# A change to a kernel

A Trainium2 kernel in Tile. Each change is traced through the code before it is run; then its result is given, and at the end why.

## The inputs

From the reference program:

~~~python
D_MODEL = 1024
BATCH = 1
SEQ = 1024
DEPTH = 1
DEC_BATCH = 8
DEC_SEQ = 8
PAST_LEN = 8192
PAGE_SIZE = 128
POOL_WINDOWS = (2, 4, 8, 16)
N_POOL_GROUPS = 4
D_POOL = D_MODEL
POOL_GROUP = D_POOL // N_POOL_GROUPS
POOL_BUF = 15
N_HEADS = 8
HEAD_K = D_MODEL // N_HEADS
HEAD_V = D_MODEL // N_HEADS
D_QK = N_HEADS * HEAD_K
D_V = N_HEADS * HEAD_V
D_CONV_CH = 2 * D_QK + D_V
CONV_W = 4
CHUNK = 64
N_BRANCH = 2
D_IN = 2 * D_POOL + 2 * D_QK + 2 * D_V + 2 * N_HEADS + N_BRANCH * D_MODEL
DEEPNORM_ALPHA = (2 * DEPTH) ** 0.25
DEEPNORM_BETA = (8 * DEPTH) ** -0.25
LN_EPS = 1e-5
RMS_EPS = 1e-6
L2_EPS = 1e-6
kernel_name = 'pool_gdn_gated_hybrid_step'
_first_inputs = setup_inputs
_narrow_inputs = setup_inputs
~~~

The reference program's inputs, by name, type and shape:

~~~text
x_prompt: float32 [1, 1024, 1024]
x_sample: float32 [8, 8, 1024]
state_pool: float32 [1, 8, 15, 1024]
state_conv: float32 [1, 8, 3, 3072]
state_delta: float32 [1, 8, 8, 128, 128]
c_prompt: float32 [1, 1024]
c_sample: float32 [8, 1024]
w_ada: float32 [1, 1024, 3072]
b_ada: float32 [1, 3072]
w_in: float32 [1, 1024, 8208]
conv_w: float32 [1, 4, 3072]
a_log: float32 [1, 8]
dt_bias: float32 [1, 8]
head_norm_w: float32 [1, 128]
pool_w: float32 [1, 4, 256, 256]
pool_scale: float32 [1, 1024]
p_a: float32 [1, 1024, 1024]
p_b: float32 [1, 1024, 1024]
w_out: float32 [1, 1024, 1024]
ln_g: float32 [1, 1024]
ln_b: float32 [1, 1024]
~~~

## The kernel

This version passes the check below. Parts that the changes do not touch are left out, as marked.

~~~python
import heapq
from contextlib import ExitStack
import numpy as np
import concourse.bass as bass
import concourse.tile as tile
from concourse import mybir
F32 = mybir.dt.float32
F32R = mybir.dt.float32r
AF = mybir.ActivationFunctionType
ALU = mybir.AluOpType
AX = mybir.AxisListType
PSUM = bass.MemoryType.PSUM
DRAM = bass.MemoryType.DRAM
D = 1024
TP = 1024
NB = 8
TS = 64
T = TP + TS
NH = 8
NK = 8
CHUNKS = [(0, 364), (364, 362), (726, 362)]
WINS = (2, 4, 8, 16)
ALPHA = 2.0 ** 0.25
L2_EPS = 1e-6
RMS_EPS = 1e-6
LN_EPS = 1e-5
EW = 1240
C_ID, C_U, C_EL, C_UB, C_LB = 0, 128, 256, 384, 448
C_S9, C_SBA, C_BS, C_BM, C_MJ, C_GS, C_IC = 512, 524, 540, 548, 556, 560, 688
C_M32 = 748
NCST = 876
# ... lines 32 to 38 left out
    same = (q[:, None] // 8) == (q[None, :] // 8)
# ... lines 40 to 53 left out
def _layout(i):
# ... lines 55 to 80 left out
    o["pb"] = mt(a["p_b"][0])
    o["wout"] = np.ascontiguousarray(
        a["w_out"][0].reshape(4, 2, 128, 2, 512).transpose(3, 0, 2, 1, 4)).reshape(2, 4, 128, 1024)
    o["poolw"] = np.ascontiguousarray(
# ... lines 85 to 99 left out
_OUTS = {"y": (T, D), "o_pool": (8, 128, 135), "o_conv": (24, 128, 27),
         "o_dp": (8, 128, 128), "o_ds": (8, 128, 1024)}
class _Timed:
    def __init__(self, eng, cost, lat, over, k):
        self.eng, self.cost, self.lat, self.over, self.k, self.t = eng, cost, lat, over, k, 0.0
# ... lines 105 to 129 left out
    def __init__(self, nc, k):
        self.nc = nc
        k.there, k.used, k.dma, k.issue = {}, {}, 0.0, 0.0
        mk = lambda eng, cost, lat, over: _Timed(eng, cost, lat, over, k)
        k.tpe = self.tensor = mk(nc.tensor, self.pe, 0.3, 0.0)
        k.tdve = self.vector = mk(nc.vector, self.dve, 0.2, 0.07)
        self.table = None
        k.tact = self.scalar = mk(nc.scalar, self.act, 0.2, 0.09)
        k.tpool = self.gpsimd = mk(nc.gpsimd, self.pool, 0.2, 0.04)
        self.sync = mk(nc.sync, None, 0.0, 0.0)
    @staticmethod
    def pe(name, n, a, kw):
        if name == "transpose":
            return 0.14
        x = a[2] if len(a) > 2 else kw["rhs"]
        c = n / 2190.0 if x.dtype == F32R else max(n / 550.0, 0.07)
        return c / 3 if a[0].shape[0] == 32 else c
    @staticmethod
    def dve(name, n, a, kw):
        if name == "scalar_tensor_tensor":
            return 0.21 + n / 770.0
        if name == "tensor_tensor":
            step = kw["in0"].ap[-1][0]
            return 0.17 + n / (900.0 if step == 1 else 520.0)
        if name == "tensor_scalar":
            return 0.24 + n / 1200.0
        return 0.18 + n / 950.0
    @staticmethod
    def pool(name, n, a, kw):
        return 0.17 + n / 400.0 if "in0" in kw else 0.17 + n / 1050.0
    def act(self, name, n, a, kw):
        f = kw["func"]
        t = 0.2 + n / 1200.0 + (0.1 if isinstance(kw.get("scale"), bass.AP) else 0.0)
        if f not in (AF.Copy, AF.Identity, AF.Square):
            if f != self.table:
                t += 1.28
            self.table = f
        return t
    def __getattr__(self, name):
        return getattr(self.nc, name)
class _K:
    def __init__(self, tc, A, dbg=None):
        self.tc, self.A, self.dbg = tc, A, dbg
        self.nc = _NC(tc.nc, self)
    def t(self, nm, dt=F32, shape=(128, T)):
        return self.X.tile(list(shape), dt, tag="t", name=nm, bufs=self.NT)
    def e(self, nm, shape=(128, EW)):
        self.live["e"] = self.live.get("e", 0) + 1
        return self.X.tile(list(shape), F32, tag="e", name=nm, bufs=self.NE)
    def tcx(self, nm, n=364):
        return self.X.tile([128, self.WC], F32, tag="tc", name=nm, bufs=self.NC)[:, :n]
    def dump(self, key, ap):
        if self.dbg is not None and key in self.dbg:
            self.nc.sync.dma_start(out=self.dbg[key], in_=ap)
    def later(self, steps, fn):
        heapq.heappush(self.todo, (self.now + steps, self.nlate, fn))
        self.nlate += 1
    def store(self, steps, out, in_):
        def go():
            yield min(steps, 1)
            yield from self.on(in_)
            self.nc.sync.dma_start(out=out, in_=in_)
        self.aux(go())
    def due(self):
        while self.todo and self.todo[0][0] <= self.now:
            heapq.heappop(self.todo)[2]()
    def flush(self):
        while self.todo:
            self.now = max(self.now, self.todo[0][0])
            self.tpe.t += 0.15
            self.due()
    def aux(self, gen):
        def step():
            g = next(gen, None)
            if g is not None:
                self.later(g, step)
        self.later(0, step)
    def drive(self, main):
        for w in main:
            if w and not self.todo:
                raise RuntimeError("waits for nothing")
            if w:
                self.now = max(self.now, self.todo[0][0])
                self.tpe.t += 0.15
            else:
                self.now += 1
            self.due()
    def ready(self, name, eng=None):
        t, e = self.there.get(name, (0.0, None))
        return t if e is None or e is eng else t + e.lat
    def on(self, *aps):
        while self.tpe.t < max(self.ready(x.tensor.name) for x in aps):
            yield 1
    def bank(self, tag, *aps):
        ring = self.rings.setdefault(tag, [])
        n = {"c": 2, "m": 2, "o": 1}[tag]
        while True:
            t = [self.ready(x.tensor.name) for x in aps]
            if len(ring) >= n:
                t.append(self.used.get(ring[-n].tensor.name, 0.0))
            if self.tpe.t >= max(t + [0.0]):
                break
            yield 1
        return self.pc(tag) if tag != "m" else self.pm()
    def free(self, lax=0.0):
        key = self.tpe.t + lax, self.nlate
        self.nlate += 1
        heapq.heappush(self.queue, key)
        while self.queue[0] != key or self.tdve.t > self.tpe.t + 1.0:
            yield 1
        heapq.heappop(self.queue)
    def room(self, tag, n, held=0):
        while self.live.get(tag, 0) + n + held > {"e": self.NE, "t": self.NT}[tag]:
            yield 1
    def gone(self, tag, n=1):
        self.live[tag] -= n
    def until(self, *flags):
        while not all(f in self.flags for f in flags):
            yield 2
    def wload(self, src):
        r = self.sb.tile([128, 1024], F32, tag="wr", name="wr", bufs=2)
        self.nc.sync.dma_start(out=r, in_=src)
        return r
    def wsplit(self, r, d=None, pool=None):
        nc = self.nc
        if pool is None:
            h, l = (self.sb.tile([128, 1024], F32R, tag=t, name=t, bufs=2) for t in ("wh", "wl"))
        else:
            h, l = (self.X.tile([128, 1024], F32R, tag=f"{t}{pool}", name=t, bufs=1) for t in ("wh", "wl"))
        def hi(s):
            nc.scalar.activation(out=h[:, s], in_=r[:, s], func=AF.Copy)
        def lo(s):
            nc.gpsimd.tensor_tensor(out=l[:, s], in0=r[:, s], in1=h[:, s].bitcast(F32),
                                    op=ALU.subtract)
        for i in range(4):
            s = slice(256 * i, 256 * i + 256)
            if d is None:
                hi(s)
                lo(s)
            else:
                self.later(d + 8 * i, lambda s=s: hi(s))
                self.later(d + 8 * i + 4, lambda s=s: lo(s))
        return h, l
    def wsrc(self, key):
        a, i = key
        return self.A["wout"][i[0], i[1]] if a == "wo" else self.A[a][i]
    def wnext(self):
        i = self.wi
        self.wi += 1
        for j in (i, i + 1, i + 2):
            if j < len(self.order) and j not in self.wraw:
                self.wraw[j] = self.wload(self.wsrc(self.order[j]))
            if j <= i + 1 and j < len(self.order) and j not in self.wsp:
                self.wsp[j] = self.wsplit(self.wraw[j], 8 if j > i else None)
        w = self.wsp[i]
        self.wsp[i] = self.wraw[i] = None
        return w
    def dense(self, key, acts, evac):
        assert self.order[self.wi] == key, (self.order[self.wi], key)
        wh, wl = self.wnext()
        if callable(evac) and getattr(evac, "late", False):
            evac = evac()
        begin = getattr(evac, "begin", None)
        if begin:
            begin(0)
        for ci, (c0, n) in enumerate(CHUNKS):
            if begin and ci < 2:
                begin(ci + 1)
            if ci == 0 and getattr(evac, "room", None):
                yield from self.room("e", evac.room)
            ps = self.ps.tile([128, 512], F32, tag="d", name="psd", bufs=3)
            i = 0
            for k in range(NK):
                ah, al = acts[k]
                ks = slice(128 * k, 128 * k + 128)
                for w, x in ((wh, ah), (wh, al), (wl, ah)):
                    self.nc.tensor.matmul(ps[:, :n], w[:, ks], x[:, c0:c0 + n],
                                          start=(i == 0), stop=(i == 23))
                    i += 1
                    if i == 24:
                        evac(ci, c0, n, ps)
                    yield 0
    def dense_k(self, key, acts, evac, done=None):
# ... lines 313 to 318 left out
        ps = [self.ps.tile([128, 512], F32, tag="d", name="psd", bufs=3) for _ in CHUNKS]
        for k in range(NK):
            ah, al = acts[k]
            ks = slice(128 * k, 128 * k + 128)
            for ci, (c0, n) in enumerate(CHUNKS):
                for i, (w, x) in enumerate(((wh, ah), (wh, al), (wl, ah))):
# ... lines 325 to 331 left out
    def pm(self, nm="psm"):
        ps = self.ps.tile([128, 512], F32, tag="m", name=nm, bufs=2)
        self.rings.setdefault("m", []).append(ps)
        return ps
    def pc(self, tag):
        ps = self.ps.tile([128, 512], F32, tag=tag, name="ps" + tag, bufs=2 if tag == "c" else 1)
        self.rings.setdefault(tag, []).append(ps)
        return ps
    @staticmethod
    def first_tiles():
        return [(3, 2), (3, 3), (6, 0), (3, 4), (6, 1), (3, 5), (6, 2), (3, 6), (6, 3), (3, 7), (6, 4), (6, 5)]
    @staticmethod
    def gates_with(g):
        x = [(6, 6), (6, 7)] + [(7, m) for m in range(8)]
        return x[2 * g:2 * g + 2]
    @staticmethod
    def seq(*gens):
        for g in gens:
            yield from g
    def split(self, src, hi, lo, eng=None):
        nc = self.nc
        nc.scalar.activation(out=hi, in_=src, func=AF.Copy)
        (eng or nc.vector).tensor_tensor(out=lo, in0=src, in1=hi.bitcast(F32), op=ALU.subtract)
    def acopy(self, o, i):
        self.nc.scalar.activation(out=o, in_=i, func=AF.Copy)
    def vcopy(self, o, i):
        self.nc.vector.tensor_copy(o, i)
    def pool(self, name, nt, ne, ntc, wc=364):
        self.NT, self.NE, self.NC, self.WC = nt, ne, ntc, wc
        return self.tc.tile_pool(name=name, bufs=1, reuse_waits="tile")
    def run(self):
        nc, tc, A = self.nc, self.tc, self.A
        W = self.W = lambda s, m: ("win", s * 8 + m)
        U, ZA, Q, K, V, ZB, GA, GB = range(8)
# ... lines 366 to 376 left out
        self.queue, self.live, self.nh = [], {}, -1
        with ExitStack() as ctx:
            self.sb = ctx.enter_context(tc.tile_pool(name="sb", bufs=1, reuse_waits="tile"))
            self.dr = ctx.enter_context(tc.tile_pool(name="dr", bufs=1, space=DRAM))
            ctx.enter_context(tc.manual_schedule())
            self.setup()
            with ExitStack() as hctx:
                self.H = hctx.enter_context(
                    tc.tile_pool(name="H", bufs=1, reuse_waits="tile", side="right"))
                p0ctx = ExitStack()
                p0 = p0ctx.enter_context(tc.tile_pool(name="p0", bufs=1, space=PSUM, reuse_waits="tile"))
# ... lines 388 to 390 left out
                with self.pool("XB", 11, 5, 0) as self.X:
                    self.start_k(acc)
                    p0ctx.close()
                    self.ps = ctx.enter_context(
                        tc.tile_pool(name="ps", bufs=1, space=PSUM, reuse_waits="tile"))
# ... lines 396 to 402 left out
    def setup(self):
        nc, A, sb = self.nc, self.A, self.sb
        one = lambda nm, shape, dt=F32: sb.tile(shape, dt, tag=nm, name=nm, bufs=1)
# ... lines 406 to 415 left out
        d = lambda nm, shape: self.dr.tile(shape, F32, tag=nm, name=nm, bufs=1)
# ... lines 417 to 435 left out
    def phase0(self, p0):
        nc, A = self.nc, self.A
# ... lines 438 to 446 left out
        acc = [[p0.tile([128, 512], F32, tag=f"a{m}{c}", name=f"a{m}{c}") for c in range(3)]
# ... lines 448 to 451 left out
        def load(j):
            wt[j] = [self.t(f"wada{s}", shape=(128, 4, 256)) for s in range(2)]
            for s in range(2):
                nc.sync.dma_start(out=wt[j][s], in_=A["wada"][j][:, 1024 * s:1024 * s + 1024])
        def loadx(j):
            xt[j] = self.t("xt")
            nc.sync.dma_start(out=xt[j], in_=A["xT"][:, j, :])
        def ada(j):
            ps = p0.tile([128, 512], F32, tag="ada", name="psada")
            for kk in range(2):
                for g in range(4):
                    kt = 2 * g + kk
                    nc.tensor.matmul(ps[32 * g:32 * g + 32, 0:256], sc[:, kt, :],
                                     wt[j][kt // 4][:, kt % 4, :], start=(kk == 0), stop=(kk == 1))
            pt = self.tcx("part", 256)
            self.acopy(pt, ps[:, 0:256])
            return pt
        def modulate(j, pt):
            pf = p0.tile([128, 512], F32, tag="sel", name="pssel")
            for s in range(2):
                nc.tensor.matmul(pf[:, 16 * s:16 * s + 9], pt[:, 128 * s:128 * s + 128],
                                 cst[:, C_S9:C_S9 + 9], start=True, stop=True)
            for s in range(2):
                nc.vector.tensor_scalar(out=mod[:, j, s, :], in0=pf[:, 16 * s:16 * s + 9],
                                        scalar1=self.bada[:, j, s:s + 1], scalar2=float(s),
                                        op0=ALU.add, op1=ALU.add)
            sh, scl = mod[:, j, 0, :], mod[:, j, 1, :]
            hf, x = self.t("hf"), xt[j]
            hi = self.H.tile([128, T], F32R, tag="t", name="hhi", bufs=16)
            lo = self.H.tile([128, T], F32R, tag="t", name="hlo", bufs=16)
            for c0, n in CHUNKS:
                cs, pn = slice(c0, c0 + n), min(c0 + n, TP)
                nc.vector.tensor_scalar(out=hf[:, c0:pn], in0=x[:, c0:pn], scalar1=scl[:, 0:1],
                                        scalar2=sh[:, 0:1], op0=ALU.mult, op1=ALU.add)
                if pn == TP:
                    nc.vector.tensor_tensor(out=v8(hf[:, TP:]), in0=v8(x[:, TP:]), in1=bc(scl[:, 1:9]),
                                            op=ALU.mult)
                    nc.vector.tensor_tensor(out=v8(hf[:, TP:]), in0=v8(hf[:, TP:]), in1=bc(sh[:, 1:9]),
                                            op=ALU.add)
                self.acopy(hi[:, cs], hf[:, cs])
            for c0, n in CHUNKS:
                cs = slice(c0, c0 + n)
                (nc.gpsimd if c0 else nc.vector).tensor_tensor(out=lo[:, cs], in0=hf[:, cs],
                                                               in1=hi[:, cs].bitcast(F32), op=ALU.subtract)
            self.h.append((hi, lo))
        def proj(j, m, c):
            hi, lo = self.h[j]
            ks = slice(128 * j, 128 * j + 128)
            wh, wl = wts[m]
            c0, n = CHUNKS[c]
            for i, (w, x) in enumerate(((wh, hi), (wh, lo), (wl, hi))):
                nc.tensor.matmul(acc[m][c][:, :n], w[:, ks], x[:, c0:c0 + n],
                                 start=(j == 0 and i == 0), stop=(j == 7 and i == 2))
        def weights(i):
            self.wraw[i] = self.wload(self.wsrc(self.order[i]))
        load(0)
        loadx(0)
# ... lines 509 to 548 left out
    def ba_weights(self, r):
        nc = self.nc
        st = self.wbas = self.one("wbas", [128, 352], F32R)
        nc.gpsimd.memset(st[:, 256:352].bitcast(F32), 0.0)
        s3 = st[:, 0:256].rearrange("p (k c) -> p k c", c=32)
        nc.gpsimd.tensor_copy(s3[:, :, 0:16], r)
        nc.gpsimd.tensor_tensor(out=s3[:, :, 16:32], in0=r, in1=s3[:, :, 0:16].bitcast(F32),
                                op=ALU.subtract)
    def start_k(self, acc):
        self.kt = {}
        for m in range(2):
            self.kt[m] = self.t("kt")
            ev = self.conv_evac(8 + m, self.kt[m])()
            for c, (c0, n) in enumerate(CHUNKS):
                ev(c, c0, n, acc[m][c])
    def put_ext(self, ext, halo, ci, c0, n, ps, eng):
        step = halo + 8
        pn = min(c0 + n, TP) - c0
        if pn:
            eng(ext[:, halo + c0:halo + c0 + pn], ps[:, :pn])
        if ci == 2:
            b0 = halo + TP
            eng(ext[:, b0:b0 + 8 * step].rearrange("p (b s) -> p b s", s=step)[:, :, halo:],
                ps[:, pn:n].rearrange("p (b s) -> p b s", s=8))
    def conv_evac(self, mt, dst):
        nc, A = self.nc, self.A
        cut = self.NE == 0
        def start():
            ext, acc = [], []
            w = lambda k: self.convw[:, mt, k:k + 1]
            def ev(ci, c0, n, ps):
                if ci == 0:
                    if cut:
                        ext.extend(self.X.tile([128, 392], F32, tag="ce", name="cext", bufs=4) for _ in CHUNKS)
# ... lines 583 to 588 left out
                pn = min(c0 + n, TP) - c0
                self.acopy(ext[ci][:, 3:3 + pn], ps[:, :pn])
                if ci == 2:
                    self.acopy(ext[2][:, 301:389].rearrange("p (b s) -> p b s", s=11)[:, :, 3:],
                               ps[:, pn:n].rearrange("p (b s) -> p b s", s=8))
                    n = TP + 88 - c0
                elif cut:
                    self.later(3, lambda: nc.gpsimd.tensor_copy(ext[ci + 1][:, 0:3], ext[ci][:, n:n + 3]))
                self.later(3, lambda: conv(ci, c0, n))
            def conv(ci, c0, n):
                if cut:
# ... lines 600 to 604 left out
                def taps():
                    yield from self.on(a)
                    for k in range(1, 4):
                        yield from self.free(0.0)
                        tap(k)
                        yield 1
                    yield from self.on(a)
                    silu(ci, c0, n)
                self.aux(taps())
            def silu(ci, c0, n):
# ... lines 615 to 619 left out
                if ci == 2:
# ... lines 621 to 624 left out
                    st = self.sb.tile([128, 9, 3], F32, tag="cst_", name="cvst", bufs=2)
# ... lines 626 to 635 left out
    def sig_evac(self, x):
        s, m = x
        dst = self.d_ga if s == 6 else self.d_gb
        def start():
            t = self.t("sg")
            def ev(ci, c0, n, ps):
                self.nc.scalar.activation(out=t[:, c0:c0 + n], in_=ps[:, :n], func=AF.Sigmoid)
                if ci == 2:
                    self.store(8, dst[m], t)
            return ev
        start.late = True
        return start
    def sig(self, x):
        return self.dense(self.W(*x), self.h, self.sig_evac(x))
    def act_evac(self, dst, func):
        def ev(ci, c0, n, ps):
            self.nc.scalar.activation(out=dst[:, c0:c0 + n], in_=ps[:, :n], func=func)
        return ev
    def gates(self):
        nc, A, cst = self.nc, self.A, self.cst
# ... lines 656 to 659 left out
        for ci, (c0, n) in enumerate(CHUNKS):
            ps = self.pm()
            for k in range(NK):
                for i, x in enumerate(self.h[k]):
                    nc.tensor.matmul(ps[:, :n], st[:, 32 * k:32 * k + 128], x[:, c0:c0 + n],
                                     start=(k == 0 and i == 0), stop=(k == 7 and i == 1))
            self.acopy(ba[0:32, c0:c0 + n], ps[0:32, :n])
            yield 4
        ps = self.pm()
# ... lines 669 to 678 left out
        nc.vector.tensor_copy(raw[0:64, 8, :], ps[0:64, 128:144])
        g3 = lambda nm: one(nm, [128, 9, 8])
        self.beta, gc, gam, kwf = g3("beta"), g3("gc"), g3("gam"), g3("kwf")
        self.gc, self.gam, self.kwf = gc, gam, kwf
# ... lines 683 to 688 left out
        V = nc.vector
# ... lines 690 to 735 left out
        V.tensor_tensor(out=kwf.rearrange("p c k -> p (c k)"), in0=ps[:, 0:72],
                        in1=gc.rearrange("p c k -> p (c k)"), op=ALU.subtract)
        gl = one("gl", [128, 128])
        nc.scalar.activation(out=gl[:, 0:64], in_=ps[:, 0:64], func=AF.Exp)
# ... lines 740 to 748 left out
    def decay(self, h):
# ... lines 750 to 756 left out
        for c in range(8):
            yield from self.free(0.0)
            s1 = gc[:, c, h:h + 1]
            V.tensor_scalar(out=e2[:, 128 * c:128 * c + 128], in0=gb[:, c, :], scalar1=s1,
                            scalar2=s1, op0=ALU.min, op1=ALU.subtract)
        s1 = gc[0:64, 8, h:h + 1]
        V.tensor_scalar(out=e2[0:64, TP:T], in0=gb[0:64, 8, 0:64], scalar1=s1,
                        scalar2=s1, op0=ALU.min, op1=ALU.subtract)
        self.gone("e")
        yield from self.on(e2)
# ... lines 767 to 776 left out
    def decays(self):
        yield from self.until("gates")
        for h in range(8):
            if h > 1:
                yield from self.until(("kk", h - 2))
            yield from self.decay(h)
    def kk(self, h):
# ... lines 784 to 789 left out
        for q in range(2):
            ps = yield from self.bank("m", kt, e2)
            for c in range(4):
                cs = slice(128 * (4 * q + c), 128 * (4 * q + c) + 128)
                nc.tensor.matmul(ps[:, 128 * c:128 * c + 128], kt[:, cs], kt[:, cs], start=True, stop=True)
            nc.vector.tensor_tensor(out=m[:, 512 * q:512 * q + 512], in0=ps, in1=e2[:, 512 * q:512 * q + 512],
# ... lines 796 to 802 left out
        for half in range(2):
            hs = slice(64 * half, 64 * half + 64)
            self.store(0, self.d_l[half, h].rearrange("c j i -> j c i"), m3[hs, :, hs])
        self.store(0, self.d_mo[h], m3[0:64, :, 64:128])
# ... lines 807 to 821 left out
    def scal(self, b):
        nc = self.nc
        V = nc.vector
        hs = slice(4 * b, 4 * b + 4)
        tmp = self.t("stmp")
        rk2 = tmp[:, 0:36].rearrange("p (c k) -> p c k", k=4)
# ... lines 828 to 846 left out
        for half in range(2):
# ... lines 848 to 852 left out
    def keys(self):
        yield from self.gates()
        self.flags.add("gates")
        for h in range(8):
            self.aux(self.kk(h))
            yield from self.until(("kk", h))
        self.flags.add("keys")
    def inverses(self):
        for b in range(2):
            yield from self.until(("scal", b))
            yield from self.invert(b, 8.0 + 16.0 * b)
# ... lines 864 to 885 left out
        nc, A, cst = self.nc, self.A, self.cst
        for half in range(2):
# ... lines 888 to 907 left out
    def invert(self, b, lax):
        nc = self.nc
        V = nc.vector
        L = self.X.tile([128, 64, 64], F32, tag="L", name="L", bufs=1)
        Tm = self.X.tile([128, 32, 64], F32, tag="T", name="Tm", bufs=1)
        P = self.X.tile([128, 2048], F32, tag="P", name="P", bufs=1)
        sn = self.X.tile([128, 64], F32, tag="snu", name="snu", bufs=1)
        rs = self.X.tile([128, 32], F32, tag="rs", name="rs", bufs=1)
# ... lines 916 to 920 left out
        for q in range(2):
# ... lines 922 to 929 left out
            for j in range(32 * q, 32 * q + 32, 8):
                self.acopy(L[:, 32 * q:64, j:j + 8],
                           P.rearrange("p (j i) -> p i j", i=64)[:, 32 * q:64, j - 32 * q:j - 32 * q + 8])
                yield 6
            yield from self.on(L)
        yield from self.on(L, sn, Tm)
        def row(i, j0):
            n, j = i // 2 + 1, i - j0
            pv = P[:, 0:n * j].rearrange("p (c j) -> p c j", j=j)
            yield from self.free(lax)
            V.tensor_tensor(out=pv, in0=Tm[:, 0:n, j0:i],
                            in1=L[:, i, j0:i].unsqueeze(1).to_broadcast([128, n, j]), op=ALU.mult)
            yield from self.free(lax)
            V.tensor_reduce(out=rs[:, 0:n], in_=pv, axis=AX.X, op=ALU.add)
            V.scalar_tensor_tensor(out=Tm[:, 0:n, i], in0=rs[:, 0:n], scalar=sn[:, i:i + 1],
                                   in1=Tm[:, 0:n, i], op0=ALU.mult, op1=ALU.add)
# ... lines 946 to 974 left out
    def invert_s(self):
        nc = self.nc
        V = nc.vector
        w = self.t("ivs")
        L = w[0:64, 0:64].rearrange("p (j i) -> p j i", i=8)
        Tm = w[0:64, 64:128].rearrange("p (i c) -> p i c", c=8)
        P = w[0:64, 128:192]
# ... lines 982 to 1016 left out
        nc, A = self.nc, self.A
        def start():
            ext = self.e("uext")
            nc.gpsimd.memset(ext[:, 0:15], 0.0)
            nc.sync.dma_start(out=ext[:, 15 + TP:15 + TP + 184], in_=A["spool"][m])
            def ev(ci, c0, n, ps):
                self.put_ext(ext, 15, ci, c0, n, ps, self.acopy)
                if ci == 2:
                    self.aux(self.pooled(m, ext))
            return ev
        start.late = True
        return start
    def pooled(self, m, ext):
        nc, A = self.nc, self.A
# ... lines 1031 to 1034 left out
        st = self.sb.tile([128, 9, 15], F32, tag="pst", name="pst", bufs=1)
# ... lines 1036 to 1042 left out
        V = nc.vector
# ... lines 1044 to 1060 left out
        self.gone("e", 2)
        hi, lo = self.po[m] = self.t("pohi", F32R), self.t("polo", F32R)
        yield from self.on(po)
        for c0, n in CHUNKS:
            s = slice(c0, c0 + n)
            self.acopy(hi[:, s], po[:, s])
            yield from self.on(hi)
            nc.gpsimd.tensor_tensor(out=lo[:, s], in0=po[:, s], in1=hi[:, s].bitcast(F32), op=ALU.subtract)
            yield 6
        self.flags.add(("po", m))
    def pool_mm(self, g):
        nc, A = self.nc, self.A
        def gated(y, m, s, ci):
            yield from self.on(y)
            nc.gpsimd.tensor_tensor(out=y[:, s], in0=y[:, s], in1=self.sz[m][:, s], op=ALU.mult)
            if ci == 2:
                self.store(0, self.d_ya[m], y)
# ... lines 1078 to 1081 left out
        for dt in range(2):
            m = 2 * g + dt
            y = self.t("ya")
            for ci, (c0, n) in enumerate(CHUNKS):
                ps = self.ps.tile([128, 512], F32, tag="d", name="psp", bufs=3)
                i = 0
                for kt in range(2):
                    ah, al = self.po[2 * g + kt]
                    for w, x in ((wh, ah), (wh, al), (wl, ah)):
# ... lines 1091 to 1093 left out
                        if i == 6:
                            s = slice(c0, c0 + n)
                            nc.scalar.activation(out=y[:, s], in_=ps[:, :n], func=AF.Copy,
                                                 scale=self.pscale[:, m:m + 1])
                            self.aux(gated(y, m, s, ci))
                        yield 0
    def pw_load(self, g):
# ... lines 1101 to 1104 left out
        def go():
            yield from self.on(r)
            self.acopy(w[:, 0], r)
            yield from self.on(w)
            self.nc.gpsimd.tensor_tensor(out=w[:, 1], in0=r, in1=w[:, 0].bitcast(F32), op=ALU.subtract)
            self.gone("e")
            self.flags.add(("pw", g))
        self.aux(go())
    def phaseB(self):
        nc = self.nc
        W = self.W
        dn = self.dense
        self.sz, self.po, self.pw = {}, {}, {}
        def zs(m):
            self.sz[m] = self.t("sz")
            return self.act_evac(self.sz[m], AF.Silu)
        def main():
            for s, h in self.first_tiles():
                if s == 3:
                    self.kt[h] = self.t("kt")
                    yield from dn(W(3, h), self.h, self.conv_evac(8 + h, self.kt[h]))
                else:
                    yield from self.sig((s, h))
            for g in range(4):
                for m in (2 * g, 2 * g + 1):
                    while m == 1 and "keys" not in self.flags:
                        yield 1
                    yield from self.room("e", 1, 2)
                    yield from dn(W(0, m), self.h, self.u_evac(m))
                yield from self.room("e", 1, 1)
                self.pw_load(g)
                for x in self.gates_with(g):
                    yield from self.sig(x)
                for m in (2 * g, 2 * g + 1):
                    yield from dn(W(1, m), self.h, zs(m))
                yield from self.pool_mm(g)
            self.flags.add("pools")
# ... lines 1142 to 1147 left out
    def s128(self, nm):
        return self.X.tile([128, 128], F32, tag="u", name=nm, bufs=12)
    def loads(self, h):
        nc = self.nc
        b, k = divmod(h, 4)
        L = {}
# ... lines 1154 to 1158 left out
        for half in range(2):
# ... lines 1160 to 1170 left out
    def loads2(self, h):
        nc, L = self.nc, self.L[h]
        L["e2"] = self.t("e2r")
        nc.sync.dma_start(out=L["e2"], in_=self.d_e2[h])
        L["qg"] = self.t("qg")
        nc.sync.dma_start(out=L["qg"][:, 0:TP].rearrange("p (c i) -> p c i", i=128),
                          in_=self.d_gm[h, 0:8].partition_broadcast(128))
        self.flags.add(("loads2", h))
    def loads3(self, h):
        nc, L = self.nc, self.L[h]
        L["s0"] = self.t("s0", shape=(128, 8, 128))
        nc.sync.dma_start(out=L["s0"], in_=self.A["s0"][h])
    def bc(self, ap, h, c0, n, p0, p1, w):
        return ap[p0:p1, c0:c0 + n, h].unsqueeze(2).to_broadcast([p1 - p0, n, w])
    def tok_major(self, src, tag, sc, h, half, g):
        nc = self.nc
        src = src[:, 512 * half:512 * half + 512].rearrange("p (c r i) -> p c r i", r=4, i=32)
        dst = self.X.tile([128, 4, 128], F32, tag=tag, name=tag, bufs=3)
# ... lines 1189 to 1200 left out
    def tok_majors(self, src, tag, sc, h, g):
        self.L[h][tag] = []
        if h > 1:
            yield from self.until(("recur", h - 2, 7))
        yield from self.tok_major(src, tag, sc, h, 0, g)
        if h:
            yield from self.until(("recur", h - 1, 3))
        yield from self.tok_major(src, tag, sc, h, 1, g)
    def pre(self, h):
        nc = self.nc
        L = self.L[h]
# ... lines 1212 to 1225 left out
        ks = L["ks"] = self.X.tile([128, 128], F32R, tag="ks", name="ks", bufs=2)
        yield from self.on(kw)
        self.acopy(ks, kw)
        yield from self.on(ks)
        nc.vector.tensor_tensor(out=ks[64:128], in0=kw[64:128], in1=ks[64:128].bitcast(F32), op=ALU.subtract)
        ps = yield from self.bank("m", L["z"], L["tt"])
        t3 = L["tt"][:, 0:TP].rearrange("p (c i) -> p c i", i=128)
        for c in range(8):
            nc.tensor.matmul(ps[0:64, 64 * c:64 * c + 64], L["z"][:, c, :], t3[64:128, c, 64:128],
                             start=True, stop=True)
        self.acopy(t3[0:64, :, 64:128], ps[0:64, :].rearrange("p (c x) -> p c x", x=64))
        yield from self.tok_majors(L["kt"], "ktok", self.kwf, h, 6.0)
    def prep(self, h):
        nc = self.nc
        L = self.L[h]
# ... lines 1241 to 1248 left out
        def scaled():
            yield from self.on(qg)
            for i in range(4):
                cs = slice(256 * i, 256 * i + 256)
                nc.gpsimd.tensor_tensor(out=qg[:, cs], in0=qg[:, cs], in1=q[:, cs], op=ALU.mult)
                yield 3
            self.flags.add(("qg", h))
        self.aux(scaled())
        for g in range(2):
            ps = yield from self.bank("m", kt, q, e2)
            for c in range(4):
                cs = slice(128 * (4 * g + c), 128 * (4 * g + c) + 128)
                nc.tensor.matmul(ps[:, 128 * c:128 * c + 128], kt[:, cs], q[:, cs], start=True, stop=True)
            gs = slice(512 * g, 512 * g + 512)
            nc.vector.tensor_tensor(out=e2[:, gs], in0=ps, in1=e2[:, gs], op=ALU.mult)
        ps = yield from self.bank("m")
# ... lines 1265 to 1267 left out
        for c0, n in CHUNKS:
            cs = slice(c0, c0 + n)
            nc.scalar.activation(out=q[:, cs], in_=q[:, cs], func=AF.Square, scale=(RMS_EPS * 128.0) ** 0.5)
            yield 3
    def recur(self, h):
        nc = self.nc
        V = nc.vector
        L = self.L[h]
        kt, qg, pt, tt, vb, ktok = (L[x] for x in ("kt", "qg", "e2", "tt", "vtok", "ktok"))
        S = None
        for c in range(8):
            cs = slice(128 * c, 128 * c + 128)
            col = lambda a: a[:, c, h:h + 1]
            if c == 4:
# ... lines 1282 to 1292 left out
            u = self.s128("uh")
            self.acopy(u, p2)
            if S is not None:
                po = (yield from self.bank("o", S, qg))[:, 0:128]
# ... lines 1297 to 1299 left out
            S1 = self.X.tile([128, 128], F32, tag="S", name="S", bufs=3)
# ... lines 1301 to 1306 left out
            nc.tensor.matmul(po, u, pt[:, cs], start=(S is None), stop=True)
            self.acopy(qg[:, cs], po)
            self.aux(self.osq(L, cs))
            S = S1
# ... lines 1311 to 1313 left out
    def osq(self, L, cs):
        nc, w = self.nc, L["q"][:, cs]
        yield from self.on(L["qg"])
        n = cs.stop - cs.start
        o2 = self.s128("o2")[:, 0:n]
        nc.scalar.activation(out=o2, in_=L["qg"][:, cs], func=AF.Square, scale=128.0 ** -0.5)
        yield from self.on(o2)
        nc.gpsimd.tensor_tensor(out=w, in0=w, in1=o2, op=ALU.add)
        L["nw"] = L.get("nw", 0) + 1
    def samples(self, h):
        nc = self.nc
        V = nc.vector
        L = self.L[h]
# ... lines 1327 to 1338 left out
        for p0 in (0, 64):
            nc.tensor.matmul(ps[p0:p0 + 64, 0:128], L["tt"][:, TP:T], r, start=True, stop=True)
        self.acopy(u, ps[:, 0:128])
        uh = self.X.tile([128, 128], F32R, tag="u", name="ush", bufs=12)
        ul = self.X.tile([128, 128], F32R, tag="u", name="usl", bufs=12)
        self.acopy(uh, u)
        nc.gpsimd.tensor_tensor(out=ul, in0=u, in1=uh.bitcast(F32), op=ALU.subtract)
        def spread(half):
            x = self.t("ux", F32R, (128, 2, 4, 128))
            for i, w in enumerate((uh, ul)):
                nc.gpsimd.tensor_tensor(
                    out=x[:, i], in0=w.bitcast(F32).unsqueeze(1).to_broadcast([128, 4, 128]),
                    in1=self.cst[:, C_BM + 4 * half:C_BM + 4 * half + 4].unsqueeze(2)
                    .to_broadcast([128, 4, 128]), op=ALU.mult)
            return x
# ... lines 1354 to 1363 left out
        V.tensor_copy(o[:, TP:T].rearrange("p (g i) -> p g i", i=16),
                      ps[:, 0:128].rearrange("p (g x i) -> p g x i", x=2, i=16)[:, :, 1, :])
        self.aux(self.osq(L, slice(TP, T)))
        for half in range(2):
            ps = yield from self.bank("m", L["ks"], ux)
# ... lines 1369 to 1383 left out
    def post0(self, h):
        nc = self.nc
        V = nc.vector
        L = self.L[h]
# ... lines 1388 to 1395 left out
        for a0, n in cut:
            s = slice(32 * a0, 32 * a0 + 32 * n)
            yield from self.free(3.0)
            V.transpose(out=wt[:, s], in_=w[:, s])
# ... lines 1400 to 1416 left out
    def post1(self, h):
        nc = self.nc
        o, yb, sz = self.L[h]["qg"], self.L[h]["e2"], self.sz[h]
        for c0, n in CHUNKS:
            cs = slice(c0, c0 + n)
            yield from self.on(yb, sz)
            nc.gpsimd.tensor_tensor(out=yb[:, cs], in0=yb[:, cs], in1=sz[:, cs], op=ALU.mult)
            yield 1
        yield from self.on(yb)
        for c0, n in CHUNKS:
            cs = slice(c0, c0 + n)
            yield from self.free(3.0)
            nc.vector.scalar_tensor_tensor(out=yb[:, cs], in0=o[:, cs], scalar=self.hnw, in1=yb[:, cs],
# ... lines 1430 to 1434 left out
    def heads(self):
        for h in range(8):
            yield from self.until(("prep", h), ("pre", h), ("vtok", h))
            self.flags.add(("start", h))
            if h < 7:
                self.loads(h + 1)
                self.flags.add(("loads", h + 1))
            yield from self.recur(h)
            self.flags.add(("recur", h))
            self.aux(self.post0(h))
    def preps(self):
        for h in range(8):
            yield from self.until(("conv", h), ("loads2", h))
            yield from self.prep(h)
            self.flags.add(("prep", h))
    def sides(self):
        for h in range(8):
            yield from self.until(("start", h), ("vs", h))
            yield from self.samples(h)
            self.flags.add(("samples", h))
# ... lines 1455 to 1477 left out
    def befores(self):
        for h in range(8):
            yield from self.until(("loads", h))
            yield from self.pre(h)
            self.flags.add(("pre", h))
    def afters(self):
        for h in range(8):
            yield from self.until(("post0", h))
            yield from self.post1(h)
            self.flags.add(("post1", h))
    def phaseD(self):
        W = self.W
        self.L, self.q, self.v, self.sz = {}, {}, {}, {}
        def main():
            for x in self.gates_with(4):
                yield from self.sig(x)
            for h in range(8):
                if h > 1:
                    while ("post0", h - 2) not in self.flags:
                        yield 1
                self.q[h] = self.t("q")
                yield from self.dense(W(2, h), self.h, self.conv_evac(h, self.q[h]))
                while h and ("vtok1", h - 1) not in self.flags:
                    yield 1
                self.v[h] = self.t("v")
                yield from self.dense(W(4, h), self.h, self.conv_evac(16 + h, self.v[h]))
                if h > 1:
                    while ("post1", h - 2) not in self.flags:
                        yield 1
                self.sz[h] = self.t("sz")
                if h < 7:
                    yield from self.dense(W(5, h), self.h, self.act_evac(self.sz[h], AF.Silu))
            self.ya, self.yar = [], {}
            for k in range(3):
                self.ya_load(k)
            yield from self.dense_k(W(5, 7), self.h, self.act_evac(self.sz[7], AF.Silu), self.ya_split)
        def first():
            yield 24
            self.loads(0)
            self.flags.add(("loads", 0))
            self.loads2(0)
            self.loads3(0)
            for h in range(1, 8):
                yield from self.until(("recur", h - 1, 4), *[("post1", i) for i in (h - 2,) if i >= 0])
                self.loads2(h)
                yield from self.until(("recur", h - 1, 6), ("samples", h - 1))
                self.loads3(h)
        self.aux(self.gate())
        self.aux(first())
        self.aux(self.heads())
        self.aux(self.preps())
        self.aux(self.sides())
        self.aux(self.befores())
        self.aux(self.vtoks())
        self.aux(self.afters())
        self.drive(main())
    def ytile(self, nm):
        return self.H.tile([128, T], F32R, tag="t", name=nm, bufs=16)
    def ya_load(self, k):
        self.yar[k] = self.t("yar")
        self.nc.sync.dma_start(out=self.yar[k], in_=self.d_ya[k])
    def ya_split(self, k):
        if k + 3 < 8:
            self.ya_load(k + 3)
        hi, lo = self.ytile("yah"), self.ytile("yal")
        self.ya.append((hi, lo))
        r = self.yar.pop(k)
        self.acopy(hi, r)
        self.later(8, lambda: (self.nc.gpsimd if k % 2 else self.nc.vector).tensor_tensor(
            out=lo, in0=r, in1=hi.bitcast(F32), op=ALU.subtract))
    def phaseD7(self):
        nc = self.nc
        ya = self.ya
        def mae(m):
            sg = {}
            def ev(ci, c0, n, ps):
                s = sg[ci]
                nc.vector.tensor_tensor(out=s, in0=ps[:, :n], in1=s, op=ALU.mult)
                self.later(6, lambda: nc.sync.dma_start(out=self.d_ma[m][:, c0:c0 + n], in_=s))
            def begin(ci):
                c0, n = CHUNKS[ci]
                sg[ci] = self.tcx("sga", n)
                nc.sync.dma_start(out=sg[ci], in_=self.d_ga[m][:, c0:c0 + n])
            ev.begin = begin
            return ev
        def main(ms):
            for m in ms:
                yield from (self.dense if m else self.dense_k)(("pa", m), ya, mae(m))
        def first():
            for m in range(7):
                yield from main([m])
                self.npa = m + 1
                if ("post1", 7) in self.flags:
                    break
# ... lines 1572 to 1575 left out
        self.X = self.xf.__enter__()
        self.yb = []
        for k in range(8):
            hi, lo = self.t("ybh", F32R), self.t("ybl", F32R)
            self.yb.append((hi, lo))
        def ysplit():
            for k in range(8):
                hi, lo = self.yb[k]
                for c0, n in CHUNKS:
                    r = self.tcx("ybr", n)
                    nc.sync.dma_start(out=r, in_=self.d_yb[k][:, c0:c0 + n])
                    self.later(16, lambda r=r, o=hi[:, c0:c0 + n]: self.acopy(o, r))
                    self.later(21, lambda r=r, o=hi[:, c0:c0 + n], l=lo[:, c0:c0 + n]:
                               nc.vector.tensor_tensor(out=l, in0=r, in1=o.bitcast(F32), op=ALU.subtract))
                    yield 9
        self.aux(ysplit())
        self.drive(main(range(self.npa, 8)))
        self.flush()
    def phaseF(self):
        nc, A = self.nc, self.A
        V = nc.vector
        mg = []
        def mge(m):
            hi, lo = self.ytile("mgh"), self.ytile("mgl")
            mg.append((hi, lo))
            sa = {}
            def ev(ci, c0, n, ps):
                s, a = sa[ci]
                cs = slice(c0, c0 + n)
                V.tensor_tensor(out=s, in0=ps[:, :n], in1=s, op=ALU.mult)
                V.tensor_tensor(out=s, in0=s, in1=a, op=ALU.add)
                self.later(6, lambda: self.acopy(hi[:, cs], s))
                self.later(11, lambda: V.tensor_tensor(out=lo[:, cs], in0=s, in1=hi[:, cs].bitcast(F32),
                                                       op=ALU.subtract))
            def begin(ci):
                c0, n = CHUNKS[ci]
                s, a = sa[ci] = self.tcx("sgb", n), self.tcx("mac", n)
                nc.sync.dma_start(out=s, in_=self.d_gb[m][:, c0:c0 + n])
                nc.sync.dma_start(out=a, in_=self.d_ma[m][:, c0:c0 + n])
            ev.begin = begin
            return ev
        wo = [[], []]
        def wprep(half):
            for j in range(3):
                mk = (lambda n: self.t(n, F32R, (128, 1024))) if half else (
                    lambda n: self.X.tile([128, 1024], F32R, tag="wo", name=n, bufs=6))
                h, l = mk("woh"), mk("wol")
                wo[half].append((h, l))
                r = self.X.tile([128, 1024], F32, tag="wor", name="wor", bufs=1)
                nc.sync.dma_start(out=r, in_=A["wout"][half, j])
                yield 24
                for i in range(4):
                    s = slice(256 * i, 256 * i + 256)
                    self.acopy(h[:, s], r[:, s])
                    self.later(4, lambda s=s, r=r, h=h, l=l: nc.gpsimd.tensor_tensor(
                        out=l[:, s], in0=r[:, s], in1=h[:, s].bitcast(F32), op=ALU.subtract))
                    yield 6
        def main():
            for m in range(8):
                yield from self.dense(("pb", m), self.yb, mge(m))
                if m == 3:
                    self.aux(wprep(0))
        self.drive(main())
        self.flush()
        row = lambda ap: ap.partition_broadcast(128)
        G = [self.t("G", shape=(128, 2, 512)) for _ in range(2)]
        for half in range(2):
            nc.sync.dma_start(out=G[0][:, half, :], in_=row(self.d_g[half, 0:1, :]))
        nc.sync.dma_start(out=G[1], in_=self.d_g.rearrange("h p c -> p h c"))
        lng, lnb = (self.t("ln")[:, 0:D] for _ in range(2))
        nc.sync.dma_start(out=lng, in_=row(A["lngb"][0:1, :]))
        nc.sync.dma_start(out=lnb, in_=row(A["lngb"][1:2, :]))
        r0 = [self.t("r0") for _ in range(5)]
        toks = [128 * i for i in range(8)] + [T - 128]
        stats = self.X.tile([128, 8, 2, 6], F32, tag="bs", name="bs", bufs=1)
        last = self.X.tile([128, 4, 6], F32, tag="bl", name="bl", bufs=1)
        xs = {}
        def xload(u):
            half, i = divmod(u, 9)
            if half == 0:
                x = r0[i // 2][:, 512 * (i % 2):512 * (i % 2) + 512]
                xs[u] = (None, x)
            else:
                y = self.X.tile([128, 1024], F32, tag="wo", name="y", bufs=6)
                x = y[:, 512:1024]
                xs[u] = (y, x)
            nc.sync.dma_start(out=x, in_=A["xtok"][toks[i]:toks[i] + 128, 512 * half:512 * half + 512])
        def norm(i, y, x):
            mv = self.X.tile([128, 5], F32, tag="mv", name="mv", bufs=2)
            n = 512 if i < 8 else 256
            x0 = xs[i][1]
            parts = [(slice(n, 512), x0[:, n:])] if n < 512 else []
            parts.append((slice(512, 1024), x))
            V.bn_aggr(out=mv[:, 0:2], in_=(stats[:, i] if i < 8 else last).rearrange("p a b -> p (a b)"))
            V.tensor_scalar(out=mv[:, 2:3], in0=mv[:, 1:2], scalar1=LN_EPS, scalar2=None, op0=ALU.add)
            nc.scalar.activation(out=mv[:, 3:4], in_=mv[:, 2:3], func=AF.Sqrt)
            def centre(cs, src):
                V.scalar_tensor_tensor(out=y[:, cs], in0=src, scalar=mv[:, 0:1], in1=lng[:, cs],
                                       op0=ALU.subtract, op1=ALU.mult)
            def out(cs):
                if i < 8:
                    nc.sync.dma_start(out=A["y"][toks[i]:toks[i] + 128, cs], in_=y[:, cs])
                else:
                    nc.sync.dma_start(out=A["y"][TP:T, cs], in_=y[64:128, cs])
            centre(*parts[0])
            V.reciprocal(out=mv[:, 2:3], in_=mv[:, 3:4])
            V.scalar_tensor_tensor(out=mv[:, 4:5], in0=mv[:, 0:1], scalar=-1.0, in1=mv[:, 2:3], op0=ALU.mult,
                                   op1=ALU.mult)
            cs = slice(0, n)
            nc.scalar.activation(out=y[:, cs], in_=x0[:, cs], func=AF.Identity, scale=mv[:, 2:3],
                                 bias=mv[:, 4:5])
# ... lines 1687 to 1690 left out
            for ps, _ in parts:
                V.scalar_tensor_tensor(out=y[:, ps], in0=y[:, ps], scalar=mv[:, 2:3], in1=lnb[:, ps],
                                       op0=ALU.mult, op1=ALU.add)
                if ps.stop == 1024:
                    out(ps)
            out(slice(0, parts[-1][0].start))
        xload(0)
        xload(1)
        for half in range(2):
# ... lines 1700 to 1702 left out
            for i, t0 in enumerate(toks):
# ... lines 1704 to 1708 left out
                tmp = self.X.tile([128, 512], F32, tag="ft", name="ft", bufs=1)
                parts = 2 if u == 17 else 1
                for c in range(parts):
                    n = 512 // parts
                    cs = slice(n * c, n * c + n)
                    ps = self.ps.tile([128, 512], F32, tag="d", name="pso", bufs=3)
                    j = 0
# ... lines 1716 to 1737 left out
def _emit(nc, tc, A, dbg=None):
    _K(tc, A, dbg).run()
def kernel(**inputs):
# ... lines 1741 to 1744 left out
    A = {k: nc.dram_tensor(k, v.shape, F32, kind="ExternalInput").ap() for k, v in arrays.items()}
    for k, s in _OUTS.items():
        A[k] = nc.dram_tensor(k, s, F32, kind="ExternalOutput").ap()
# ... lines 1748 to 1761 left out
~~~

## The check

Each version is built for the chip and then run in the instruction-level simulator with its race detector on. The run must end, and the outputs must be finite and agree with the reference within bounds. A version can fail by a data race, a semaphore race, a deadlock, NaN or inf, wrong values, a read of memory that it has not written, or a refusal by the build. The simulator fills memory that was never written with NaN and refuses most reads of bytes that still belong to an earlier tile. Tile gives a tile its slot at its first write; tiles of one tag take their slots in the order in which the code first writes them, while other ready work may be reordered; a deadlock over slots is found when the kernel is built. The race detector takes semaphore waits and drains, with what follows from them, as order. Queue order serves between TensorE's matmuls and transposes, except in the row-tile case below; on another engine it does not order a compute instruction's write after an earlier compute instruction's read, whatever the distance. It also counts as data races, when nothing orders them, two engines on one PSUM bank and 32-partition quadrant, reads included; two matmuls from different row tiles of one tiling mode into one bank and quadrant; and two Pool instructions in which different Q7 cores both read or both write the same 16 partitions, the cores being counted from each operand's start partition. A wait on an engine's compute instruction covers its earlier compute instructions. Most reads of SBUF or PSUM bytes last written under another tensor's name are refused, padding included.

## Change 1, to the kernel above

~~~diff
--- before.py
+++ after.py
@@ -477,8 +477,7 @@
                                         op0=ALU.add, op1=ALU.add)
             sh, scl = mod[:, j, 0, :], mod[:, j, 1, :]
             hf, x = self.t("hf"), xt[j]
-            hi = self.H.tile([128, T], F32R, tag="t", name="hhi", bufs=16)
-            lo = self.H.tile([128, T], F32R, tag="t", name="hlo", bufs=16)
+            hi, lo = self.ytile("hhi"), self.ytile("hlo")
             for c0, n in CHUNKS:
                 cs, pn = slice(c0, c0 + n), min(c0 + n, TP)
                 nc.vector.tensor_scalar(out=hf[:, c0:pn], in0=x[:, c0:pn], scalar1=scl[:, 0:1],
@@ -1532,7 +1531,9 @@
         self.aux(self.afters())
         self.drive(main())
     def ytile(self, nm):
-        return self.H.tile([128, T], F32R, tag="t", name=nm, bufs=16)
+        self.nh += 1
+        i = self.nh % 16
+        return self.H.tile([128, T + 8], F32R, tag=f"t{i}", name=nm, bufs=1)[:, i // 2:i // 2 + T]
     def ya_load(self, k):
         self.yar[k] = self.t("yar")
         self.nc.sync.dma_start(out=self.yar[k], in_=self.d_ya[k])
@@ -1621,8 +1622,7 @@
                     lambda n: self.X.tile([128, 1024], F32R, tag="wo", name=n, bufs=6))
                 h, l = mk("woh"), mk("wol")
                 wo[half].append((h, l))
-                r = self.X.tile([128, 1024], F32, tag="wor", name="wor", bufs=1)
-                nc.sync.dma_start(out=r, in_=A["wout"][half, j])
+                r = self.wload(A["wout"][half, j])
                 yield 24
                 for i in range(4):
                     s = slice(256 * i, 256 * i + 256)
~~~

### Trace

1. The hunks in order.
 - `modulate`: `hi, lo` now come from `self.ytile`, in pool `H`.
 - `ytile`: one tag `"t"` with 16 buffers becomes tags `t0`..`t15` with one buffer each, width `T + 8`, viewed at `[:, i // 2:i // 2 + T]`; the counter `self.nh` is used.
 - `wprep`: `r` moves from `X` tag `wor` (bufs=1) to `wload`, which is pool `sb`, tag `wr`, bufs=2, [128, 1024] F32.

2. Does the counter keep tiles of one slot apart? `self.nh` starts at -1. `modulate` makes nh 0..15, so h[0] is t0/t1 and h[7] is t14/t15. `ya_split` makes 16..31, so ya[0] is again t0/t1. `mge` makes 32..47, so mg[3] is t6/t7. Each reuse goes from h[k] to ya[k] to mg[k]. The printed `dense_k` does not show where `done` is called. The mg tiles follow the flushed `pa` matmuls, which are ya's readers. The rotation keeps 16 buffers, as the old tag had.

3. Does the shifted view leave bytes unwritten? For i=15 the view is columns 7..1094 of 1096; for i=0 it is 0..1087. A given tag always has the same shift. `acopy(hi, r)` writes 1088 columns, and the CHUNKS loops write 0..1087 of the view. Readers slice the same view, so the padding is never read.

4. Are the operands legal? A shift of 7 elements is 28 bytes, a multiple of 4. The Trainium skill's SBUF page asks for starts at a multiple of the element size. It states no stricter rule for float32r, so an odd start leaves only a small doubt.

5. Space: `H` grows by 16 × 32 = 512 bytes per partition, while phase F's `X` gives back 4096. The totals in the other phases cannot be formed because `setup` and parts of `run` are left out.

6. Who else uses tag `wr`? `wnext` loads order[i+2] through `wload` and splits order[i+1] with `self.wsplit(self.wraw[j], 8 if j > i else None)`. At the normal rate, `wnext` for pb3 loads pb5's raw tile and delays pb4's split. Those readers are issued at +8..+36, within the 72 matmul steps of pb3. At `wnext` for pb4, pb6 is then loaded into pb4's old slot, whose readers have all been issued. Two slots suffice for this pattern.

7. Where does the extra tile land? After the dense of m=3, `self.aux(wprep(0))` pushes its first step at now = N. `main` does not yield there: it enters dense for pb4 directly. `wnext` loads pb6, then queues pb5's split:
 - hi(0..3) at N+8, N+16, N+24, N+32;
 - lo(0..3) at N+12, N+20, N+28, N+36.

 After the first matmul yields, `drive` sets now = N+1 and `due` starts `wprep`. Its `wload` is the third `wr` tile. The two slots hold pb5, still unsplit, and pb6, whose split only starts with the next dense. The new DMA must wait for pb5's slot, hence for every pb5 reader, up to hi(3) and lo(3).

8. Do those readers come before the consumer of the new tile? `yield 24` puts the first `self.acopy(h[:, s], r[:, s])` at N+25. The next copies come at N+31, N+37 and N+43. pb5's hi(3) is issued at N+32. Both are `nc.scalar.activation`, and the whole emission is inside `tc.manual_schedule()`. The Trainium skill's PSUM page states that ScalarE's queue is strict FIFO. So the Scalar engine reaches the copy at N+25 first.

9. The cycle follows:
 - the copy at N+25 waits for the DMA of `wout[0, 0]`;
 - that DMA waits for pb5's `wr` slot;
 - the slot waits for `hi(3)` of pb5;
 - `hi(3)` stands behind the copy at N+25 on the Scalar engine.

 Could the DMA take pb6's slot instead? pb6's readers are issued after about N+72, later still, so the cycle remains. The old `wor` tile had its own slot, and its first load waited on no weight split.

10. Would a reordering rescue it? hi(3) of pb5 is ready work, so a scheduler free to hoist it would break the cycle. The manual schedule suggests emission order is kept. The later rounds j=1 and j=2 place further `wr` tiles between the weight loads under the same pressure.

11. Weighing: the `ytile` hunks close through the mod-16 rotation, with small doubts on the odd float32r start and 512 bytes of space. The `wr` sharing gives a circular wait in phase F that depends only on fixed step counts. Since slot cycles are found when the kernel is built, the forecast is a deadlock.

Verdict before the run: it deadlocks (chance of passing: 8 in 100).

### Result

The version deadlocked.

~~~text
DeadlockException: Deadlock detected!
Tile wr_12939 (needed by I-12940, InstDMACopy from kernel.py::127) is waiting for a slot of tag 'wr' (without tag= or offset=, a tile's tag is its name) of pool 'sb' (bufs=2); all of that tag's slots are held by wr_12812, wr_12925.
If the tiles on a line above must be live at the same time, raise bufs= for their tag or give some of them another tag.
  line 1748, in kernel: with tile.TileContext(nc) as tc:
~~~

## Trying a fix

Steps 7 to 9 found it. wr_12939, first written by I-12940, is the `wout` tile of `wprep`; wr_12812 and wr_12925 are the raw tiles of pb5 and pb6. The repair needs staging outside `wr`, and `wol` already has room of the right size.

~~~diff
--- before.py
+++ after.py
@@ -1623,5 +1623,6 @@
                 h, l = mk("woh"), mk("wol")
                 wo[half].append((h, l))
-                r = self.wload(A["wout"][half, j])
+                r = l.bitcast(F32)
+                nc.sync.dma_start(out=r, in_=A["wout"][half, j])
                 yield 24
                 for i in range(4):
~~~

The raw weights land in `wol`; each quarter is copied to `woh` before the subtraction overwrites it in place, so no `wr` or `wor` slot is needed and no space is added. In half 0 six `wo` tiles meet six buffers. In half 1 `wol` takes its `t` slot at the load, earlier than before, beside likely nine others. The float32 view of a float32r tile has a precedent in `ba_weights`. The 512 bytes and odd starts in `H` remain small risks. Chance of passing: 83 in 100.

The patched version was refused by the build.

~~~text
DOES NOT COMPILE: [INTERNAL_ERROR] [NCC_INLA001] Unhandled exception with message: === BIR verification failed ===
Reason: Instruction output is consumed by FP32r matmult I-13435 but is not rounded to FP32r
Instruction: I-12939
Opcode: DMACopy
Instruction Source: (DMACopy: I-12939)Source Kernel "kernel:"File "kernel.py",line 127
Output index: 0
Argument AP:
Access Pattern: [[1024,128],[1,1024]]
Offset: 0
Memory Location: {wol_12938}@SB<0,128384>(128x4096)#Internal DebugInfo: <wol_12938||[128, 1024]>
[cut]
~~~

### A second try, on top of the first

The run shows that the first deadlock is gone, but the patch fell short: its DMA, I-12939, writes `wol_12938` as float32, and matmul I-13435 consumes that output, so the verifier wants it rounded to FP32r. The text is cut after the Memory Location line. The later rounding subtraction does not excuse the DMA; the raw weights need a float32 tile of their own. In half 0 the `wr` slots hold pb5 and pb6, as before, but the 512-column `ft` buffer is idle until the output loop. Two pieces of 512 columns per tile fit it, each read before the next is loaded. In half 1 `ft` is busy with `tmp`, while at most one `wr` slot likely holds an unsplit weight, so the change's sharing of `wr` can stay there.

~~~diff
--- before.py
+++ after.py
@@ -1623,12 +1623,17 @@
                 h, l = mk("woh"), mk("wol")
                 wo[half].append((h, l))
-                r = l.bitcast(F32)
-                nc.sync.dma_start(out=r, in_=A["wout"][half, j])
-                yield 24
                 for i in range(4):
+                    if i % 2 == 0:
+                        if half:
+                            r = self.sb.tile([128, 512], F32, tag="wr", name="wor", bufs=2)
+                        else:
+                            r = self.X.tile([128, 512], F32, tag="ft", name="wor", bufs=1)
+                        nc.sync.dma_start(out=r, in_=A["wout"][half, j][:, 256 * i:256 * i + 512])
+                        yield 12
                     s = slice(256 * i, 256 * i + 256)
-                    self.acopy(h[:, s], r[:, s])
-                    self.later(4, lambda s=s, r=r, h=h, l=l: nc.gpsimd.tensor_tensor(
-                        out=l[:, s], in0=r[:, s], in1=h[:, s].bitcast(F32), op=ALU.subtract))
+                    o = slice(256 * (i % 2), 256 * (i % 2) + 256)
+                    self.acopy(h[:, s], r[:, o])
+                    self.later(4, lambda s=s, o=o, r=r, h=h, l=l: nc.gpsimd.tensor_tensor(
+                        out=l[:, s], in0=r[:, o], in1=h[:, s].bitcast(F32), op=ALU.subtract))
                     yield 6
         def main():
~~~

Each piece's last subtraction is issued 4 steps after its copy and the next load 6 steps after, so every slot is asked for only once its earlier readers are issued. Two pieces of 24 steps keep the 48-step round, and only ScalarE and Pool write the matmul operands. No tag grows. The risk is half 1: the left-out output loop could hold both `wr` slots at once, though the two-slot count makes that unlikely. Chance of passing: 83 in 100.

The patched version passed the check.

The pass confirms that staging `wout` apart from the unsplit `pb` tiles removes the deadlock, and that separate float32 staging meets the FP32r rule; the patched version was not run on a chip. This cures the fault. It gives up sharing `wr` in half 0 and shortens the gap from load to first copy from 24 steps to 12. Half 1's slot count guessed at left-out lines, and no run tested that branch alone. No other printed place needs mending.

## Why change 1 failed

A tile waits while all slots of its tag are held, by the first message; by the code's step counts, the last readers of a held tile come after the new tile's first copy. Before the change, `wor` had its own slot, so no `pb` split stood in its way.

The second message adds a rule, for this DMA of `wout`: its output, consumed by an FP32r matmul, must be rounded to FP32r. A DMA of raw float32 into `wol` breaks it, even though a rounding subtraction overwrites those bytes later.

Whether Tile stopped on ScalarE's queue order or already on the emission order at the DMA is not shown.

On a chip. The build stops while the instructions are being ordered, so no program exists and nothing reaches a chip.

The trace in hindsight. The forecast was right, and steps 7 to 9 decided it. The ring arithmetic of step 2 and the 512 and 4096 bytes of step 5 hold. One detail of step 7 is false, without effect on the forecast: it has `wnext` load pb6 and then queue pb5's split, but the loop over `(i, i + 1, i + 2)` queues pb5's split first and loads pb6 last.

Step 10 rested on a guess about how far `tc.manual_schedule()` keeps emission order; the result shows that nothing rescued the cycle. Steps 2 and 5 touched left-out lines. The patched version keeps `ytile` with its shifted views, so the doubts about the odd float32r start and the extra bytes close for the build and the simulator.

To carry over. When a tile is moved into a tag that another stream already prefetches into, count the tiles live at the moment of the new request. Check whether the holders' last readers have to wait for the new tile: one way is that they are issued later than its first reader on the same in-order engine.
